# A change to a kernel

A Trainium2 kernel in Tile. Each change is traced through the code before it is run; then its result is given, and at the end why.

## The inputs

From the reference program:

~~~python
D_MODEL = 1024
BATCH = 1
SEQ = 1024
DEPTH = 2
HEAD_DIM = 64
ATTN_HEADS = 8
ATTN_KV_HEADS = 2
ATTN_GROUP = ATTN_HEADS // ATTN_KV_HEADS
WINDOW = 128
ATTN_BLOCK = 128
ROPE_THETA = 10000.0
RET_HEADS = 4
RET_DK = 64
RET_DV = 64
RET_CHUNK = 128
GLA_HEADS = 4
GLA_DK = 32
GLA_DV = 64
GLA_CHUNK = 64
GLA_GATE_RANK = 16
GLA_GATE_NORMALIZER = 16.0
EPS = 1e-6
ATTN_W = ATTN_HEADS * HEAD_DIM
RET_W = RET_HEADS * RET_DV
GLA_W = GLA_HEADS * GLA_DV
D_MIX = ATTN_W + RET_W + GLA_W
IN_SIZES = (
    ATTN_HEADS * HEAD_DIM, ATTN_KV_HEADS * HEAD_DIM, ATTN_KV_HEADS * HEAD_DIM, ATTN_W,
    RET_HEADS * RET_DK, RET_HEADS * RET_DK, RET_HEADS * RET_DV, RET_W,
    GLA_HEADS * GLA_DK, GLA_HEADS * GLA_DK, GLA_HEADS * GLA_DV, GLA_W,
    GLA_GATE_RANK,
)
D_IN = sum(IN_SIZES)
IN_SPLITS = [int(s) for s in np.cumsum(IN_SIZES)[:-1]]
kernel_name = "hymba_style_swa_retention_gla_hybrid"
_drawn_inputs = setup_inputs
def setup_inputs(seed: int = 0) -> dict:
    key = jax.random.key(seed)
    ks = jax.random.split(key, 16)
    f32 = jnp.float32
    x = jax.random.normal(ks[0], (BATCH, SEQ, D_MODEL), f32)
    c = jax.random.normal(ks[1], (BATCH, D_MODEL), f32)
    positions = jnp.broadcast_to(jnp.arange(SEQ, dtype=jnp.int32)[None, :], (BATCH, SEQ))
    w_mod = jax.random.normal(ks[2], (DEPTH, D_MODEL, 3 * D_MODEL), f32) * (0.5 * D_MODEL ** -0.5)
    b_mod = jax.random.normal(ks[3], (DEPTH, 3 * D_MODEL), f32) * 0.01
    pre_norm_gain = 1.0 + 0.02 * jax.random.normal(ks[4], (DEPTH, D_MODEL), f32)
    post_norm_gain = 1.0 + 0.02 * jax.random.normal(ks[5], (DEPTH, D_MODEL), f32)
    w_in = jax.random.normal(ks[6], (DEPTH, D_MODEL, D_IN), f32) * (D_MODEL ** -0.5)
    attn_sinks = 0.5 * jax.random.normal(ks[7], (DEPTH, ATTN_HEADS), f32)
    gla_gate_w = jax.random.normal(ks[8], (DEPTH, GLA_GATE_RANK, GLA_HEADS * GLA_DK), f32) * (GLA_GATE_RANK ** -0.5)
    gla_gate_b = 0.01 * jax.random.normal(ks[9], (DEPTH, GLA_HEADS * GLA_DK), f32)
    gla_norm_gain = 1.0 + 0.02 * jax.random.normal(ks[10], (DEPTH, GLA_DV), f32)
    w_out = jax.random.normal(ks[11], (DEPTH, D_MIX, D_MODEL), f32) * (D_MIX ** -0.5)
    return {"x": x, "c": c, "positions": positions, "w_mod": w_mod, "b_mod": b_mod,
            "pre_norm_gain": pre_norm_gain, "post_norm_gain": post_norm_gain, "w_in": w_in,
            "attn_sinks": attn_sinks, "gla_gate_w": gla_gate_w, "gla_gate_b": gla_gate_b,
            "gla_norm_gain": gla_norm_gain, "w_out": w_out}
def setup_inputs(seed=0):
    import zlib
    import numpy as np
    out = dict(_drawn_inputs(seed))
    spreads = {}
    factors = {'b_mod': 2.88,
     'pre_norm_gain': 3.588,
     'post_norm_gain': 6.445,
     'attn_sinks': 22.73,
     'gla_gate_b': 8.0,
     'gla_norm_gain': 8.0}
    for name, (base, spread) in spreads.items():
        noise = np.random.default_rng([zlib.crc32(name.encode()), seed]).standard_normal(out[name].shape)
        drawn = base * np.exp(spread * noise) if base else spread * noise
        out[name] = __import__('jax').numpy.asarray(drawn.astype(out[name].dtype))
    for name, factor in factors.items():
        out[name] = (out[name] * factor).astype(out[name].dtype)
    return out
~~~

## The kernel

This version passes the check below. Parts that the changes do not touch are left out, as marked.

~~~python
import math
from contextlib import ExitStack
import numpy as np
import concourse.bass as bass
import concourse.tile as tile
from concourse import bass_utils, mybir
from concourse._compat import with_exitstack
F32 = mybir.dt.float32
F32R = mybir.dt.float32r
I32 = mybir.dt.int32
AF = mybir.ActivationFunctionType
ALU = mybir.AluOpType
AX = mybir.AxisListType
P = 128
D = 1024
S = 1024
DEPTH = 2
NT = S // P
NP_ = NT // 2
KT = D // P
EPS = 1e-6
AQ, AK, AV, AG = 0, 512, 640, 768
RQ, RK, RV, RG = 1280, 1536, 1792, 2048
GQ, GK, GV, GG, GA = 2304, 2432, 2560, 2816, 3072
D_IN = 3088
UNITS = [
    ("gg", GG), ("rg", RG),
    ("rq", RQ), ("rk", RK), ("rv", RV),
    ("gqk", GQ), ("gv", GV),
    ("kv", AK), ("aq0", AQ), ("aq1", AQ + 256),
    ("ag0", AG), ("ag1", AG + 256),
# ... lines 32 to 45 left out
for _t, _w in zip(TOK, (0, 2)):
    PLACE.append(dict(gg=_w, rg=5, rq=6, rk=_w, rv=5, gqk=6, gv=_w, kv=5, aq0=6, aq1=_w, ag0=5, ag1=_w,
                      o0=_t[0], o1=_t[1], o2=5, o3=6))
LOG_CLAMP = -24.0
def host_constants():
    f = np.float32
    c = {}
    c["ident"] = np.eye(P, dtype=f)
    i = np.arange(P)
    rope = np.power(f(10000.0), -np.arange(0, 64, 2, dtype=f) / f(64))
    ret = f(1.0) / np.power(f(10000.0), np.arange(32, dtype=f) / f(31))
    freq = np.concatenate([rope, ret]).astype(f)
    c["freq"] = np.broadcast_to(freq, (P, 64)).copy()
    c["causal"] = (i[:, None] <= i[None, :]).astype(f)
# ... lines 60 to 67 stand in the diff
        cdt[64 * (h % 2):64 * (h % 2) + 64, h // 2] = cd[h]
    c["cdt"] = cdt
    c["ones"] = np.ones((P, 4), f)
    r = np.ones((P, 256), f)
    r[:, ::32] = 0.0
    c["rmask"] = r
    c["hmask"] = (i[:, None] // 32 == np.arange(4)[None, :]).astype(f)
# ... lines 75 to 78 left out
def trunk(ctx: ExitStack, tc: tile.TileContext, ins, cst, out):
    nc = tc.nc
    V, A, G, T = nc.vector, nc.scalar, nc.gpsimd, nc.tensor
# ... lines 82 to 84 left out
    cp = ctx.enter_context(tc.tile_pool(name="const", bufs=1))
    bp = ctx.enter_context(tc.tile_pool(name="big", bufs=1))
    gp = ctx.enter_context(tc.tile_pool(name="work", bufs=2))
    ps = ctx.enter_context(tc.tile_pool(name="psum", bufs=3, space=bass.MemoryType.PSUM))
    dr = ctx.enter_context(tc.tile_pool(name="dram", bufs=1, space=bass.MemoryType.DRAM))
    uid = [0]
    def nm(s):
        uid[0] += 1
        return f"{s}_{uid[0]}"
    def t2(dt=F32):
        return gp.tile([P, 512], dt, tag="t2", name=nm("t2"), bufs=B2)
    def t1(dt=F32):
        return gp.tile([P, 256], dt, tag="t1", name=nm("t1"), bufs=B1)
    def stage():
        return gp.tile([P, 512], F32, tag="st", name=nm("st"), bufs=BST)
    def small(w, dt=F32):
        return gp.tile([P, w], dt, tag="sm", name=nm("sm"), bufs=BS)
    def mm():
        return ps.tile([P, 512], F32, tag="mm", name=nm("mm"), bufs=MMB)
    def aux(dt=F32):
        return ps.tile([P, 512], dt, tag="aux", name=nm("aux"), bufs=8 - MMB)
# ... lines 106 to 113 left out
    def eng(k):
        return G if EN[k] == "G" else V
    def copy(k, dst, src):
        if EN[k] == "A":
            A.activation(dst, src, AF.Copy)
        else:
            V.tensor_copy(dst, src)
    def dma(k, dst, src):
        {"S": nc.sync, "A": A, "P": G}[EN[k]].dma_start(dst, src)
    def h4(ap):
        return ap.rearrange("p (h q) -> p h q", h=4)
# ... lines 125 to 127 left out
    def mult(dst, lhsT, rhs, start, stop, cost=None):
        T.matmul(dst, lhsT, rhs, start=start, stop=stop)
        if cost is not None:
            clk[0] += cost
            return
        n = 1
        for d in rhs.shape[1:]:
            n *= d
        c = n / 2400.0
        if rhs.dtype == F32R:
            c = max(c, 0.107 if lhsT.shape[-1] > 64 else 0.055)
        else:
            c = max(4 * c, 0.21 if n > 2 else 0.03)
        clk[0] += c
    def transp(dst, src, idn):
        T.transpose(dst, src, idn)
        clk[0] += 0.056 if src.dtype == F32R else 0.109
    def lat(key, l):
        return L[key + "@1"] if l and key + "@1" in L else L[key]
    def job(gen):
        jobs.append([clk[0], None, gen])
    def flag(name, lat=0.0):
        flags[name] = clk[0] + lat
# ... lines 151 to 165 left out
    def pump():
        moved = True
        while moved:
            moved = False
            for j in list(jobs):
                r = ready(j)
                if r is not None and r <= clk[0]:
                    step(j)
                    moved = True
                    break
    def await_flag(name):
        while name not in flags or flags[name] > clk[0]:
            pump()
# ... lines 179 to 185 left out
    def cload(name, dt=F32, eng=nc.sync):
        a = cst[name]
        t = cp.tile(list(a.shape), dt, name="c_" + name)
        eng.dma_start(t, a)
        return t
    c_nat = small(8)
    nc.sync.dma_start(c_nat, c_in.rearrange("o (p k) -> p (o k)", p=P))
    ident = cload("ident", eng=A)
    ones = cload("ones", eng=A)
    allones = ones[:, 0:1].to_broadcast((P, P))
    pos_i = gp.tile([8, P], I32, tag="t1", name="posi", bufs=B1)
    A.dma_start(pos_i, pos_in.rearrange("o (t p) -> (o t) p", p=P))
    freq = cload("freq", eng=A)
    c_act = cp.tile([P, 8], F32, name="c_act")
    th0 = small(8)
    A.activation(th0, c_nat, AF.Tanh, scale=0.5)
    V.scalar_tensor_tensor(c_act, th0, 1.0, c_nat, ALU.add, ALU.mult)
    V.tensor_scalar(c_act, c_act, 0.5, None, ALU.mult)
    mhalf = cp.tile([P, 4], F32, name="mhalf")
    V.memset(mhalf, -0.5)
    xs = dr.tile([NT, P, D], F32, name="xs")
    mixS = dr.tile([NT, P, 2, KT, P], F32, name="mixS")
    mixF = dr.tile([NT, P, KT, P], F32, name="mixF")
# ... lines 209 to 215 stand in the diff
        rows = t1()[0:16, 0:P]
        eng.dma_start(rows[0:8, :], b_mod[l:l + 1, j * D:(j + 1) * D].rearrange("o (k p) -> (o k) p", p=P))
        eng.dma_start(rows[8:16, :], pre_g[l:l + 1, :].rearrange("o (k p) -> (o k) p", p=P))
        return rows
    def mod_rows_t(rows, pool=aux):
        pr = pool()
        transp(pr[:, 0:16], rows, ident[0:16, 0:16])
# ... lines 223 to 225 left out
    def mod_cols(l, j, hh, pm, rc):
        res = modc[(l, j)]
        ks = slice(4 * hh, 4 * hh + 4)
        if j == 0:
            V.tensor_tensor(res[:, ks], pm[:, 0:4], rc[:, ks], ALU.add)
        else:
            col = small(4)
            V.tensor_tensor(col, pm[:, 0:4], rc[:, ks], ALU.add)
            V.scalar_tensor_tensor(res[:, ks], col, 1.0, rc[:, 8 + 4 * hh:12 + 4 * hh], ALU.add, ALU.mult)
    def mod_tile(l, j):
        modc[(l, j)] = cp.tile([P, KT], F32, name=nm(f"mod{j}"), tag=f"mod{j}")
    def mod_first(rws, between):
# ... lines 238 to 241 left out
        def finish(hh, row, acc):
            pc = mm()
# ... lines 244 to 247 left out
            ks = slice(4 * hh, 4 * hh + 4)
            col = small(4)
            V.tensor_tensor(col, pc[:, 4:8], rc[1][:, ks], ALU.add)
            V.scalar_tensor_tensor(gain[:, ks], col, 1.0, rc[1][:, 8 + 4 * hh:12 + 4 * hh], ALU.add, ALU.mult)
            V.tensor_tensor(shift[:, ks], pc[:, 0:4], rc[0][:, ks], ALU.add)
            flag(("modh", 0, hh), 0.0)
# ... lines 254 to 281 left out
    def mod_third(l, j):
# ... lines 283 to 290 left out
        for hh in range(2):
# ... lines 292 to 296 left out
            for k in range(KT):
# ... lines 298 to 303 left out
                yield lat("mod2", l)
            yield lat("mod3", l)
            pm = aux()
            if j < 2:
# ... lines 308 to 310 left out
                if j == 0:
                    flag(("modh", l, hh), lat("mod4", l))
            else:
                mult(pm, allones, acc, True, True)
                gain = stage()
                nc.sync.dma_start(gain, post_g[l:l + 1, 512 * hh:512 * hh + 512].to_broadcast((P, 512)))
                V.tensor_tensor(res[:, 512 * hh:512 * hh + 512], pm, gain, ALU.mult)
            yield lat("mod5", l)
        flag(("mod", l, j), lat("mod6", l))
    def mod_all(l, js, after=None):
        if after is not None:
            yield (0.0, after)
        for j in js:
            yield from mod_third(l, j)
    sincos = cp.tile([P, NT, 2, 64], F32, name="sincos")
    TWO_PI = 2.0 * math.pi
    def cw_consts(scale):
        rest = TWO_PI
        cs = []
        for _ in range(4):
# ... lines 331 to 333 left out
            cs.append(v)
            rest -= v
        return [v * scale for v in cs]
    MAGIC = 1.5 * 2.0 ** 23
    posr = gp.tile([8, P], F32, tag="t1", name="posr", bufs=B1)
    V.tensor_copy(posr, pos_i)
    pposf = aux()
    transp(pposf[:, 0:8], posr, ident[0:8, 0:8])
    posf = small(8)
# ... lines 343 to 353 stand in the diff
        yield
# ... lines 355 to 366 stand in the diff
        V.tensor_scalar(red, red, PIF, -PIF, ALU.min, ALU.max)
        yield
        rv = red.rearrange("p (t k) -> p t k", t=NT)
        sn, cs = sincos[:, :, 0, :], sincos[:, :, 1, :]
        A.activation(cs, rv, AF.Sin, scale=0.5)
        A.activation(sn, rv, AF.Sin)
        V.scalar_tensor_tensor(cs, cs, -2.0, cs, ALU.mult, ALU.mult)
# ... lines 374 to 392 stand in the diff
    queue, flying = [], []
    def convert():
        conv, st = flying.pop(0)
        conv(*st)
    def loader(l):
        while queue or flying:
            if queue:
# ... lines 400 to 403 left out
                yield lat("ld1", l)
            else:
                convert()
                yield lat("ld2", l)
# ... lines 408 to 417 left out
    def request(l, n, issue, conv):
        queue.append((n, issue, conv))
        if not loading[0]:
            loading[0] = True
            job(loader(l))
    def used(l, name):
        await_flag(("w", l, name))
        return unit(l, name)
    def load(l, name, first=None):
        if l >= DEPTH:
            return
        src = w_out[l] if name[0] == "o" else w_in[l]
        wt = unit(l, name)
        sv = src[ORDER[name]]
        def issue(kc):
            st = stage().rearrange("p (k n) -> p k n", k=2)
            dma("lw", st, sv[:, 2 * kc:2 * kc + 2, :])
            return (st,)
        def conv(kc, st):
            hi, lo = (wt[:, a, 2 * kc:2 * kc + 2, 0:256] for a in range(2))
            if name[0] == "o" and kc == 3:
                A.activation(hi, st, AF.Copy, scale=gnc[:, l:l + 1])
                V.scalar_tensor_tensor(lo, st, gnc[:, l:l + 1], f(hi), ALU.mult, ALU.subtract)
            else:
                if first == 0:
                    A.activation(hi, st, AF.Copy)
                elif first == 1:
                    V.tensor_copy(hi, st)
                else:
                    copy(f"whi{kc}", hi, st)
                e = G if first == 0 or name[0] == "o" and kc == 2 else eng(f"wlo{kc}")
                e.tensor_tensor(lo, st, f(hi), ALU.subtract)
            if kc == 3:
                if name == "gg":
                    gt = wt[:, :, :, 256:272]
                    st = t1()
                    sg = st[:, 0:128].rearrange("p (k n) -> p k n", k=KT)
                    nc.sync.dma_start(sg, w_ga[l])
                    A.activation(gt[:, 0], sg, AF.Copy)
                    V.tensor_tensor(gt[:, 1], sg, f(gt[:, 0]), ALU.subtract)
                flag(("w", l, name))
        for kc in range(KT // 2):
            if first is not None:
                conv(kc, *issue(kc))
            else:
                request(l, 1, lambda kc=kc: issue(kc), lambda st, kc=kc: conv(kc, st))
# ... lines 464 to 479 left out
    def sw_first(name):
        def conv(k, x, y=None):
# ... lines 482 to 489 left out
            if k == 3:
                flag(("sw", name))
# ... lines 492 to 497 left out
    def sw_second():
        drain()
        for k in range(4):
# ... lines 501 to 503 left out
            eng("sd").tensor_tensor(s2, s3, s2, ALU.add)
            sw_split("T2", k, s2, "t2")
# ... lines 506 to 508 left out
            yield L["sw1"]
        for name in ("T2", "T3", "T4"):
            flag(("sw", name))
    PASSES = ((0, 0), (1, 0), (0, 1))
    def accum(dst, lhs_of, rhs_of, ks=range(KT)):
        q = 0
        for a, b in PASSES:
            for k in ks:
                mult(dst, lhs_of(a, k), rhs_of(b, k), q == 0 and ks[0] == 0, q == 3 * len(ks) - 1 and ks[-1] == KT - 1)
                q += 1
                if q % (CHUNK if len(dst.shape) == 2 else CHUNK // 2 + 1) == 0:
                    pump()
    def project(dst, l, t, w, n=256, ks=range(KT)):
        if ks[-1] == KT - 1:
            await_flag(("hT", l, t))
        c = slice((t % 2) * P, (t % 2) * P + P)
        h = hT[(l, t // 2)]
        accum(dst, lambda a, k: h[:, a, k, c], lambda b, k: w[:, b, k, 0:n], ks)
    def project_T(pm, l, hf, w, c):
# ... lines 528 to 536 stand in the diff
        sst = small(1)
        V.tensor_tensor(sst, ss[:, 0:1], ss[:, 1:2], ALU.add)
        return rstd_of(sst, 1, 1.0 / D, EPS)
    hT = {}
    mark = [None] * 4
    eb = []
    def squares(xt, to):
        ss = small(2)
        for j in range(2):
            A.activation(to[j], xt[j], AF.Square, accum_out=ss[:, j:j + 1])
        return ss
    def pre(l, t, xt, early=False, soon=False):
        p, tt = divmod(t, 2)
        if tt == 0:
            hT[(l, p)] = place(TOK[l][p])
        h = hT[(l, p)]
        xn = [t2(), t2()]
        r = rstd2(squares(xt, xn))
        for j in range(2):
            if EN[f"xn{j}"] == "A":
                A.activation(xn[j], xt[j], AF.Copy, scale=r)
            else:
                V.tensor_scalar(xn[j], xt[j], r, None, ALU.mult)
        yield 0.5 if early else L["pf1"] if soon else lat("pre1", l)
        at = {}
        def turn(kt, bank, i):
            at[kt] = bank[:, i * P:(i + 1) * P]
            transp(at[kt], xn[kt // 4][:, kt % 4 * P:(kt % 4 + 1) * P], ident)
# ... lines 565 to 571 left out
        for j in range(2):
            yield (0.0, ("modh", l, j))
            if late:
                with tc.issue_after(mark[2].ins):
                    V.tensor_tensor(*late.pop(), ALU.subtract)
# ... lines 577 to 580 left out
            hf = t2()
            for k in range(4):
                kt = 4 * j + k
                ks = slice(k * P, (k + 1) * P)
# ... lines 585 to 608 left out
    def mix_tile(dt=F32R):
        return gp.tile([P, 2, KT, P], dt, tag="mx", name=nm("mx"), bufs=2)
    rws = [mod_rows(0, 0, A), mod_rows(0, 1, A)]
    xe = {}
    for t in range(2):
        xk = gp.tile([P, D], F32, tag=f"kT{t}", name=nm("xk"), bufs=1)
        xe[t] = [xk[:, 512 * j:512 * j + 512] for j in range(2)]
        load_x(t, xe[t], A)
    xm = mix_tile(F32).rearrange("p a k q -> p (a k q)")
    for t in (2, 3):
        xe[t] = [xm[:, 1024 * (t - 2) + 512 * j:1024 * (t - 2) + 512 * j + 512] for j in range(2)]
    def between(hh, k):
        if hh == 0 and k == -1:
            load(0, "gg", 0)
        elif hh == 0 and k == 3:
            for t in range(2):
                job(pre(0, t, xe[t], True))
            pump()
        elif hh == 0 and k == 5:
            clk[0] += 0.6
            pump()
# ... lines 630 to 632 left out
    with tc.tile_pool(name="first", bufs=1) as wp:
        mod_first(rws, between)
    ap = ctx.enter_context(tc.tile_pool(name="big1", bufs=1))
    arenas.append(ap.tile([P, 4 * SLOT], F32R, name="arena1"))
    with tc.issue_after(mark[0].ins), tc.issue_after(mark[3].ins):
        for t in (2, 3):
            job(pre(0, t, xe[t], soon=True))
        pump()
    with tc.issue_after(mark[0].ins), tc.issue_after(mark[1].ins):
        load(0, "rg", 1)
    for t in range(4, NT):
        job(pre_first(t))
    pump()
    causal = cload("causal")
    mask2 = cload("mask2", I32)
# ... lines 648 to 655 stand in the diff
    with tc.issue_after(mark[3].ins):
        V.tensor_scalar(gnc, gnc, 0.5, None, ALU.mult)
    kv = {}
    gat = []
    def new_ga():
        gat.append(gp.tile([P, NT * P], F32R, tag="kT1", name=nm("gaT"), bufs=1)[:, 0:512])
        G.memset(f(gat[-1]), 1.0)
    stR = cp.tile([P, 2, P], F32, name="stR")
# ... lines 664 to 666 left out
    def gla_tiles():
        for b in range(2):
            z_ = mix_tile(F32).rearrange("p a k q -> p (a k q)")
# ... lines 670 to 678 left out
    nc.sync.dma_start(sinkn, sinks.rearrange("(o a) b -> o (a b)", o=1).to_broadcast((P, 16)))
# ... lines 680 to 683 left out
    gwf = t1()
    G.memset(gwf, 0.0)
    for l in range(DEPTH):
# ... lines 687 to 689 left out
        nc.sync.dma_start(gwf[48:50, c], gb_in[l:l + 1, :].to_broadcast((2, P)))
    gwv = gwf.rearrange("p (l n) -> p l n", l=2)
    G.tensor_copy(gwt, gwv)
    G.tensor_tensor(gwt[32:49], gwv[32:49], f(gwt[32:49]), ALU.subtract)
    def rotary(dst, src, nh, t, kind):
        s4 = src.rearrange("p (h c k) -> p h c k", h=nh, c=2)
        sn = sincos[:, t, 0, kind * 32:kind * 32 + 32]
        cs = sincos[:, t, 1, kind * 32:kind * 32 + 32]
        b = gp.tile([P, 256], F32, tag="tr", name=nm("tr"), bufs=1)
        b4 = b[:, 0:nh * 64].rearrange("p (h c k) -> p h c k", h=nh, c=2)
        d4 = dst.rearrange("p (h c k) -> p h c k", h=nh, c=2)
        V.tensor_tensor(d4, s4, cs.unsqueeze(1).unsqueeze(1).to_broadcast((P, nh, 2, 32)), ALU.mult)
        snb = sn.unsqueeze(1).to_broadcast((P, nh, 32))
        V.tensor_tensor(b4[:, :, 0, :], s4[:, :, 1, :], snb, ALU.mult)
        V.tensor_tensor(b4[:, :, 1, :], s4[:, :, 0, :], snb, ALU.mult)
        V.tensor_tensor(d4[:, :, 0, :], d4[:, :, 0, :], b4[:, :, 0, :], ALU.subtract)
        V.tensor_tensor(d4[:, :, 1, :], d4[:, :, 1, :], b4[:, :, 1, :], ALU.add)
    def new_kv():
        kv.clear()
        kv["kT"] = [gp.tile([P, NT * P], F32R, tag=f"kT{a}", name=nm("kT"), bufs=1) for a in range(2)]
        kv["v"] = {}
    def split(hi, lo, src):
        A.activation(hi, src, AF.Copy)
        V.tensor_tensor(lo, src, f(hi), ALU.subtract)
    def split_later(mq, q, name):
        yield lat("aq6", name[1])
        for j in range(2):
            split(mq[:, 0, j], mq[:, 1, j], q[j])
        flag(name, lat("aq2", name[1]))
    def attn_kv(l, t, pk):
        kr = t1()[:, 0:P]
        v = kv["v"]
        v[t] = gp.tile([P, P], F32, tag="va", name=nm("va"), bufs=VDB)
        A.activation(v[t], pk[:, 128:256], AF.Copy)
        rotary(kr, pk[:, 0:128], 2, t, 0)
        yield lat("kv1", l)
        pt = aux()
# ... lines 727 to 737 stand in the diff
            project_T(pm, l, hf, w_, c * P)
            V.tensor_tensor(u[c], pm, cs, ALU.mult)
            V.tensor_tensor(w[1 - c], pm, sn, ALU.mult)
            pump()
        V.tensor_tensor(u[0], u[0], w[0], ALU.subtract)
        V.tensor_tensor(u[1], u[1], w[1], ALU.add)
        q = w
        for j in range(2):
            A.activation(q[j], u[j], AF.Copy)
            for r in range(2):
                dst, src = 64 * r + 32 * (1 - j), 64 * r + 32 * j
                dma("qst", q[j][dst:dst + 32], u[1 - j][src:src + 32])
        mq = mix_tile().rearrange("p a k q -> p (a k q)").rearrange("p (a j n) -> p a j n", a=2, j=2)
        kv[(hf, g)] = mq
        job(split_later(mq, q, ("q", l, hf, g)))
    def attn_run(l):
        for hf in range(2):
            for g in range(2):
                for t in range(4 * hf, 4 * hf + 4):
                    yield (lat("aq7" if hf else "aq1", l), ("q", l, hf, g))
                    yield (0.0, ("kT", l, t))
                    job(attn_q(l, t, g, kv[(hf, g)]))
    def attn_q(l, t, g, q):
        sm = gp.tile([P, 4, 129], F32, tag="smx", name=nm("smx"), bufs=SMB)
# ... lines 762 to 764 left out
        else:
            vd = gp.tile([P, P], F32, tag="vd", name=nm("vd"), bufs=3)
            G.tensor_tensor(vd, kv["v"][t], kv["v"][t - 1], ALU.subtract)
# ... lines 768 to 770 left out
        for j in range(2):
            qc = slice(P * (t % 4), P * (t % 4) + P)
            for i, (a, b) in enumerate(PASSES):
                for r in range(2):
                    rr = slice(64 * r, 64 * r + 64)
                    mult(pss[r][:, j * n:(j + 1) * n], q[rr, a, j, qc], kv["kT"][b][rr, cols],
# ... lines 777 to 786 left out
        V.tensor_reduce(mx, sm, AX.X, ALU.max, negate=True)
# ... lines 788 to 806 left out
        po = aux()
# ... lines 808 to 829 left out
    def head_norm_gate(l, t, po, gate, scale, eps, kt0):
        sq = t1()
        A.activation(sq, po, AF.Square)
        ss = small(4)
        V.tensor_reduce(ss, h4(sq), AX.X, ALU.add)
        r = rstd_of(ss, 4, scale, eps)
        g1 = t1()
        V.tensor_tensor(h4(g1), h4(po), r.unsqueeze(2).to_broadcast((P, 4, 64)), ALU.mult)
        eng("hng").tensor_tensor(g1, g1, gate, ALU.mult)
        yield lat("hn1", l)
        pt = aux()
        for j in range(2):
            transp(pt[:, j * P:(j + 1) * P], g1[:, j * P:(j + 1) * P], ident)
        store_mix(l, t, kt0, pt[:, 0:256].rearrange("p (k q) -> p k q", k=2), 2)
        flag(("mix", l, t, kt0), lat("hn2", l))
    def silu2(pg):
        th = t1()
        A.activation(th, pg, AF.Tanh, scale=0.5)
        sg = t1()
        V.scalar_tensor_tensor(sg, th, 1.0, pg, ALU.add, ALU.mult)
        return sg
    def gla_logits(l, t, pg, pa):
# ... lines 852 to 860 left out
        pt = aux()
# ... lines 862 to 874 left out
        A.activation(e, e, AF.Exp, scale=-1.0)
        A.activation(e, e, AF.Ln, bias=1.0)
# ... lines 877 to 903 left out
        for s, dst in enumerate((dC[:, 0:64], dC[:, 64:192], dC[:, 192:384], dB[:, 256:512])):
# ... lines 905 to 922 left out
    def gla_core(l, p, qk, vs):
# ... lines 924 to 932 left out
        for s, src in enumerate((dC[:, 0:64], dC[:, 64:192], dC[:, 192:384])):
# ... lines 934 to 944 left out
        pt = aux()
# ... lines 946 to 949 left out
        for c in range(2):
            sp = [aux() for _ in range(4)]
            for s in range(1, 4):
                for h in range(4):
                    r = slice(32 * h, 32 * h + 32)
                    mult(sp[h][:, P + 32 * s:P + 32 * s + 32], kxz[r, s - 1, c],
                         q1[r, P * c + 32 * s:P * c + 32 * s + 32], True, True, 0.054)
            for s in range(4):
                for h in range(4):
                    r = slice(32 * h, 32 * h + 32)
                    dst = sp[h][:, 0:P].rearrange("p (b i) -> p b i", i=32)[:, :, 8 * s:8 * s + 8]
                    mult(dst, kds[s][r, P * c:P * c + P], cb32(ad[:, 0:256])[r, c, :, 8 * s:8 * s + 8],
                         True, True, 0.054)
            for h in range(4):
                A.activation(scz[:, c, h, 32:P], sp[h][:, P + 32:2 * P], AF.Copy)
                V.copy_predicated(scz[:, c, h, :], mask2, sp[h][:, 0:P])
            yield lat("gc3", l)
        yield lat("gc4", l)
        for c in range(2):
            t = 2 * p + c
            v = vs[c]
            if c:
                yield lat("gc6", l)
            if t > 0:
                yield (0.0, ("stG", l, t))
            po = aux()
            if t > 0:
                mult(po[:, 0:256], qb[:, c * P:(c + 1) * P], stG.rearrange("p h d -> p (h d)"), True, False)
            for h in range(4):
                mult(po[:, 64 * h:64 * h + 64], scz[:, c, h], v[:, 64 * h:64 * h + 64],
                     t == 0, t == 0 or h == 3)
            if t < NT - 1:
# ... lines 982 to 985 left out
                V.scalar_tensor_tensor(stC, stC, g[:, c, 24:25], pst[:, 0:64], ALU.mult, ALU.add)
                eng("stx").tensor_tensor(stG, stC.unsqueeze(1).to_broadcast((P, 4, 64)),
                                         hmask.unsqueeze(2).to_broadcast((P, 4, 64)), ALU.mult)
                flag(("stG", l, t + 1), lat("gc5", l))
            job(gla_out(l, t, po[:, 0:256]))
    def gla_out(l, t, po):
# ... lines 992 to 1018 stand in the diff
            V.tensor_tensor(scv[:, c:4:2], sp[c][:, 0:256].rearrange("p (h q) -> p h q", h=2),
                            causal.unsqueeze(1).to_broadcast((P, 2, P)), ALU.mult)
        yield lat("rc3", l)
        if t > 0:
            yield (0.0, ("stR", l, t))
# ... lines 1024 to 1030 stand in the diff
        if t < NT - 1:
            pst = aux()
            for j in range(2):
                mult(pst[:, j * P:(j + 1) * P], k[:, j * P:(j + 1) * P], v[:, j * P:(j + 1) * P], True, True)
            for c in range(2):
                r = slice(64 * c, 64 * c + 64)
                blk = stR[r, :, 64 * c:64 * c + 64]
                V.tensor_tensor(blk, blk, pst[r, 0:256].rearrange("p (j n) -> p j n", j=2)[:, :, 64 * c:64 * c + 64],
                                ALU.add)
            V.tensor_tensor(stR, stR, cdt.unsqueeze(2).to_broadcast((P, 2, P)), ALU.mult)
# ... lines 1041 to 1047 stand in the diff
        accum(pm.rearrange("p (s n) -> p s n", s=2),
              lambda a, k: mixt[:, a, k, :], lambda b, k: both(w0[:, b, k, 0:256], w1[:, b, k, 0:256]))
        A.activation(yg, pm, AF.Square, accum_out=ss[:, nh:nh + 1])
        V.tensor_tensor(yg, pm, modg[l][:, 512 * nh:512 * nh + 512], ALU.mult)
    def y_last(l, mixt, ss, yg):
        s3 = small(3)
        for u in range(2):
            pm = mm()[:, 0:256]
            w = used(l, f"o{2 + u}")
            accum(pm, lambda a, k: mixt[:, a, k, :], lambda b, k: w[:, b, k, 0:256])
            c = slice(256 * u, 256 * u + 256)
            A.activation(yg[:, c], pm, AF.Square, accum_out=s3[:, u:u + 1])
            if u == 0:
                V.tensor_tensor(s3[:, 2:3], ss[:, 0:1], s3[:, 0:1], ALU.add)
# ... lines 1062 to 1065 left out
    def load_mix(l, t):
# ... lines 1067 to 1072 left out
        mixt = mix_tile()
        for a in range(2):
            dma("lmix", f(mixt[:, a]), mixS[t, :, a])
        return mixt
    def finish(l, t, ss, yg, r=None):
        r = rstd2(ss) if r is None else r
        xt = [t2(), t2()]
        for j in range(2):
            sl = slice(512 * j, 512 * j + 512)
            dma("lx", xt[j], x_in[0, t * P:(t + 1) * P, sl] if l == 0 else xs[t, :, sl])
            V.scalar_tensor_tensor(xt[j], yg[j], r, xt[j], ALU.mult, ALU.add)
            dma("sx", out[0, t * P:(t + 1) * P, sl] if l == DEPTH - 1 else xs[t, :, sl], xt[j])
        yield lat("fin1", l)
        if l + 1 < DEPTH:
            yield from pre(l + 1, t, xt)
    def prod(dst, a, name, start=True, stop=True, c=slice(0, 512)):
# ... lines 1089 to 1153 left out
    def last_output(l, load_mix):
        gcol = [modg[l][:, 0:512], modg[l][:, 512:1024]]
        def kept(src=None):
# ... lines 1157 to 1162 left out
        def summed(yg, bank, s, ss, nh, c=slice(0, 512)):
# ... lines 1164 to 1172 left out
        for p in range(PLAIN // 2):
            x, ss, yg = [], [], []
# ... lines 1175 to 1204 left out
        for p in range(PLAIN // 2, NP_):
            cur, nxt = nxt, Pair(l, p + 1) if p + 1 < NP_ else None
            e, o = 2 * p, 2 * p + 1
            ss, yg = {}, {}
# ... lines 1209 to 1267 left out
    def table_job():
        yield L["tb1"]
        for _ in tables():
            yield L["tb2"]
        flag("tables", 2.0)
        yield from tables_T()
    gates_done = [0] * DEPTH
    def layer(l):
        if l == 0:
            job(table_job())
        new_ga()
        def do_gates(name, p):
            w = used(l, name)
            for t in (2 * p, 2 * p + 1):
                pg = mm()
                if name == "gg":
                    project(pg[:, 0:272], l, t, w, 272)
                    job(gla_logits(l, t, pg[:, 0:256], pg[:, 256:272]))
                else:
                    project(pg[:, 0:256], l, t, w)
                    dma("ssr", srS[t], silu2(pg[:, 0:256]))
                pump()
            if p == NP_ - 1:
                load(l, "rk" if name == "gg" else "rv")
            if name == "gg" and p % 2:
                job(gla_log(l, p // 2))
        for n in ((1, 1, 1, 1), (3, 1))[l]:
# ... lines 1295 to 1298 left out
            if l == 0 and p0 == 0:
                load(l, "rq")
            gates_done[l] += n
        job(mod_all(l, (2,)))
        if l + 1 < DEPTH:
            job(mod_all(l + 1, (1, 0), ("mod", l, 2)))
        for p in range(NP_):
            job(gla_decays(l, p))
        G.memset(stR, 0.0)
# ... lines 1308 to 1315 stand in the diff
                    pm = mm()
                    project(pm[:, 0:256], l, t, w)
# ... lines 1318 to 1330 stand in the diff
        vs = {}
        def do_gqk(hf, kk):
            pm = mm()
            project_T(pm, l, hf, used(l, "gqk"), kk * P)
            for p in (2 * hf, 2 * hf + 1):
                if not kk:
                    qks[p] = t2()
                d, x = qks[p][:, 256 * kk:256 * kk + 256], pm[:, 256 * (p % 2):256 * (p % 2) + 256]
                if kk:
                    copy("gk", d, x)
                else:
                    A.activation(d, x, AF.Copy, scale=QSC)
            pump()
            if hf and kk:
                load(l, "aq0")
        def do_gv(p):
            for t in (2 * p, 2 * p + 1):
                pm = mm()
                project(pm[:, 0:256], l, t, used(l, "gv"))
                vs[t] = t1()
                copy("gv", vs[t], pm[:, 0:256])
                if t % 2:
                    job(gla_core(l, p, qks[p], (vs[t - 1], vs[t])))
                pump()
            if p == NP_ - 1:
                load(l, "aq1")
        def do_kv(p):
            if p == 0:
                new_kv()
            for t in (2 * p, 2 * p + 1):
                pk = mm()
                project(pk[:, 0:256], l, t, used(l, "kv"))
                job(attn_kv(l, t, pk))
                pump()
# ... lines 1365 to 1406 left out
        for hf in range(2):
# ... lines 1408 to 1415 left out
        for hf in range(2):
# ... lines 1417 to 1427 left out
            if not hf:
# ... lines 1429 to 1431 left out
                else:
                    load(l, "o0")
                    load(l, "o1")
# ... lines 1435 to 1439 left out
        for t in range(NT - 2):
            mx[t + 1] = load_mix(l, t + 1)
            ss = small(2)
            yg = [t2(), t2()]
            for nh in range(2):
                y_half(l, t, nh, mx[t], ss, yg[nh])
            job(finish(l, t, ss, yg))
            pump()
        hold = {}
        for t in range(NT - 2, NT):
            if t + 1 < NT:
                mx[t + 1] = load_mix(l, t + 1)
            hold[t] = (mx[t], small(2), [t2(), t2()])
            y_half(l, t, 0, hold[t][0], hold[t][1], hold[t][2][0])
        load(l + 1, "gg")
        for t in range(NT - 2, NT):
            r = None
            if t == NT - 1:
# ... lines 1458 to 1460 left out
            job(finish(l, t, hold[t][1], hold[t][2], r))
            pump()
        load(l + 1, "rg")
        load(l + 1, "rq")
    for l in range(DEPTH):
        layer(l)
    while jobs:
        clk[0] = max(clk[0], min(r for r in map(ready, jobs) if r is not None))
# ... lines 1469 to 1475 stand in the diff
FIN = 1
_INS = ["x", "c", "positions", "w_mod", "b_mod", "pre_norm_gain", "post_norm_gain", "w_in", "attn_sinks",
        "gla_gate_w", "gla_gate_b", "gla_norm_gain", "w_out", "w_ga", "w_last"]
def kernel(**inputs):
    import concourse.bacc as _bacc
    nc = _bacc.Bacc("TRN2", target_bir_lowering=False, num_devices=1)
    arrays, ins, cst = {}, {}, {}
# ... lines 1483 to 1488 stand in the diff
    w_out = np.asarray(inputs["w_out"])[:, orows, :]
    def blocks(a, starts, n):
        return np.stack([a[:, :, c:c + n].reshape(-1, KT, P, n).transpose(0, 2, 1, 3) for c in starts], 1)
    inputs["w_in"] = blocks(w_in, [c for _, c in UNITS[:NIN]], 256)
    inputs["w_ga"] = blocks(w_in, [GA], 16)[:, 0]
    inputs["w_out"] = blocks(w_out, [c for _, c in UNITS[NIN:]], 256)[:DEPTH - 1]
    inputs["w_last"] = w_out[DEPTH - 1].reshape(KT, P, 2, 512).transpose(2, 0, 1, 3)
    inputs["w_mod"] = np.asarray(inputs["w_mod"]).reshape(DEPTH, P, KT, 3, 2, 512).transpose(0, 3, 4, 1, 2, 5)
    for name in _INS:
        a = np.ascontiguousarray(inputs[name])
        arrays[f"in_{name}_dram"] = a
        ins[name] = nc.dram_tensor(f"in_{name}_dram", a.shape, mybir.dt.from_np(a.dtype), kind="ExternalInput").ap()
    for name in CNAMES:
        a = np.ascontiguousarray(CONSTS[name])
# ... lines 1503 to 1509 stand in the diff
    return r.results[0]["out_0_dram"]
~~~

## The check

Each version is built for the chip and then run in the instruction-level simulator with its race detector on. The run must end, and the outputs must be finite and agree with the reference within bounds. A version can fail by a data race, a semaphore race, a deadlock, NaN or inf, wrong values, a read of memory that it has not written, or a refusal by the build. The simulator fills memory that was never written with NaN and refuses most reads of bytes that still belong to an earlier tile. Tile gives a tile its slot at its first write; tiles of one tag take their slots in the order in which the code first writes them, while other ready work may be reordered; a deadlock over slots is found when the kernel is built. The race detector takes semaphore waits and drains, with what follows from them, as order. Queue order serves between TensorE's matmuls and transposes, except in the row-tile case below; on another engine it does not order a compute instruction's write after an earlier compute instruction's read, whatever the distance. It also counts as data races, when nothing orders them, two engines on one PSUM bank and 32-partition quadrant, reads included; two matmuls from different row tiles of one tiling mode into one bank and quadrant; and two Pool instructions in which different Q7 cores both read or both write the same 16 partitions, the cores being counted from each operand's start partition. A wait on an engine's compute instruction covers its earlier compute instructions. Most reads of SBUF or PSUM bytes last written under another tensor's name are refused, padding included.

## Change 1, to the kernel above

~~~diff
--- before.py
+++ after.py
@@ -60,8 +60,8 @@
     c["mask2"] = ((i[:, None] <= i[None, :]) & (i[:, None] // 32 == i[None, :] // 32)).astype(np.int32)
     c["curmask"] = (i[:, None] >= i[None, :]).astype(np.int32)
     gam = 1.0 - 2.0 ** (-5.0 - np.arange(4, dtype=np.float64))
-    c["qdec"] = (gam[None, :] ** (i[:, None] + 1.0)).astype(f)
-    c["kdec"] = (0.125 * gam[None, :] ** (-(i[:, None] + 1.0))).astype(f)
+    c["reps"] = (4.0 * EPS * gam[None, :] ** (-2.0 * (i[:, None] + 1.0))).astype(f)
+    c["vdec"] = (gam[None, :] ** (-(i[:, None] + 1.0))).astype(f)
     cd = (gam ** 128.0)
     cdt = np.zeros((P, 2), f)
     for h in range(4):
@@ -209,7 +209,7 @@
     aoS = dr.tile([NT, P, 4, P], F32, name="aoS")
     sgS = dr.tile([NT, P, 256], F32, name="sgS")
     srS = dr.tile([NT, P, 256], F32, name="srS")
-    tabS = dr.tile([NP_, P, 2, 256], F32, name="tabS")
+    tabS = dr.tile([P, S], F32, name="tabS")
     modc = {}
     modg = {}
     def mod_rows(l, j, eng=nc.sync):
@@ -343,11 +343,11 @@
     V.tensor_copy(posf, pposf[:, 0:8])
     def tables():
         PIF = float(np.nextafter(np.float32(math.pi), np.float32(0)))
-        ang = t2()
+        tmp = mix_tile(F32).rearrange("p a k q -> p (a k q)").rearrange("p (i n) -> p i n", i=4)
+        ang, nn, n2, red = (tmp[:, i] for i in range(4))
         V.tensor_tensor(ang.rearrange("p (t k) -> p t k", t=NT), posf.unsqueeze(2).to_broadcast((P, NT, 64)),
                         freq.unsqueeze(1).to_broadcast((P, NT, 64)), ALU.mult)
         yield
-        nn = t2()
         V.tensor_scalar(nn, ang, 1.0 / (TWO_PI * 4096.0), MAGIC, ALU.mult, ALU.add)
         yield
         V.tensor_scalar(nn, nn, MAGIC, None, ALU.subtract)
@@ -355,12 +355,10 @@
         for cv in cw_consts(4096.0):
             V.scalar_tensor_tensor(ang, nn, -cv, ang, ALU.mult, ALU.add)
             yield
-        n2 = t2()
         V.tensor_scalar(n2, ang, 1.0 / TWO_PI, MAGIC, ALU.mult, ALU.add)
         yield
         V.tensor_scalar(n2, n2, MAGIC, None, ALU.subtract)
         yield
-        red = t2()
         for i, cv in enumerate(cw_consts(1.0)):
             V.scalar_tensor_tensor(red, n2, -cv, red if i else ang, ALU.mult, ALU.add)
             yield
@@ -374,19 +372,14 @@
         yield
         V.tensor_scalar(cs, cs, 1.0, None, ALU.add)
     def tables_T():
-        for p in range(NP_):
-            yield L["tt1"]
-            rep_ = t2()
-            V.tensor_copy(rep_.rearrange("p (s t h k) -> p s t h k", s=2, t=2, h=4),
-                          sincos[:, 2 * p:2 * p + 2, :, 0:32].rearrange("p t s k -> p s t k").unsqueeze(3)
-                          .to_broadcast((P, 2, 2, 4, 32)))
-            yield L["tt2"]
+        for i in range(2):
+            yield L["tt1"] if i == 0 else L["tt2"]
             pt = aux()
-            for i in range(4):
-                transp(pt[:, i * P:(i + 1) * P], rep_[:, i * P:(i + 1) * P], ident)
+            for t in range(4):
+                transp(pt[:, t * P:(t + 1) * P], sincos[:, 4 * i + t].rearrange("p s k -> p (s k)"), ident)
             tb = t2()
             A.activation(tb, pt, AF.Copy, scale=0.125)
-            nc.sync.dma_start(tabS[p], tb.rearrange("p (s n) -> p s n", s=2))
+            nc.sync.dma_start(tabS[:, 512 * i:512 * i + 512], tb)
     gnc = cp.tile([P, DEPTH], F32, name="gnc")
     def unit(l, name):
         return place(PLACE[l][name])
@@ -528,9 +521,15 @@
         h0, h1 = hT[(l, 2 * hf)], hT[(l, 2 * hf + 1)]
         accum(pm.rearrange("p (s n) -> p s n", s=2), lambda a, k: w[:, a, k, c:c + P],
               lambda b, k: both(h0[:, b, k, :], h1[:, b, k, :]))
+    def project_P(pm, l, p, w, c):
+        h = hT[(l, p)]
+        accum(pm, lambda a, k: w[:, a, k, c:c + P], lambda b, k: h[:, b, k, :])
     def rstd_of(ss, w, scale, eps):
         r = small(w)
-        V.tensor_scalar(r, ss, scale, eps, ALU.mult, ALU.add)
+        if isinstance(eps, float):
+            V.tensor_scalar(r, ss, scale, eps, ALU.mult, ALU.add)
+        else:
+            V.scalar_tensor_tensor(r, ss, scale, eps, ALU.mult, ALU.add)
         G.tensor_tensor(r, r, mhalf[:, :w], ALU.pow)
         return r
     def rstd2(ss):
@@ -648,8 +647,8 @@
     curmask = cload("curmask", I32)
     rmask = cload("rmask")
     hmask = cload("hmask")
-    qdec = cload("qdec")
-    kdec = cload("kdec")
+    reps = cload("reps")
+    vdec = cload("vdec")
     cdt = cload("cdt")
     for r in range(2):
         nc.sync.dma_start(gnc[64 * r:64 * r + 64], gn_in.rearrange("l k -> k l"))
@@ -727,11 +726,13 @@
         transp(pt[:, 0:P], kr, ident)
         split(kv["kT"][0][:, t * P:(t + 1) * P], kv["kT"][1][:, t * P:(t + 1) * P], pt[:, 0:P])
         flag(("kT", l, t), lat("kv2", l))
+    def tab_load(d, r, c, n):
+        for h in range(4):
+            nc.sync.dma_start(d[32 * h:32 * h + 32], tabS[r:r + 32, c:c + n])
     def attn_rot(l, hf, g, w_):
         sn, cs = t2(), t2()
         for s, d in ((0, sn), (1, cs)):
-            nc.sync.dma_start(d.rearrange("p (s n) -> p s n", s=2),
-                              tabS[2 * hf:2 * hf + 2, :, s, :].rearrange("s p n -> p s n"))
+            tab_load(d, 64 * s, 512 * hf, 512)
         u, w = [t2(), t2()], [t2(), t2()]
         for c in range(2):
             pm = mm()
@@ -992,27 +993,52 @@
         gate = t1()
         dma("lsg", gate, sgS[t])
         yield from head_norm_gate(l, t, po, gate, 1.0 / 64.0, EPS, 6)
-    def ret_rot(t, src, dec_):
+    def ret_q(l, p, w):
+        tab = t2()
+        for i in range(2):
+            tab_load(tab[:, 256 * i:256 * i + 256], 64 * i + 32, 256 * p, 256)
+        pm = mm()
+        for c in range(2):
+            project_P(pm[:, 256 * c:256 * c + 256], l, p, w, c * P)
+        def two(x):
+            return x.rearrange("p (c n) -> p c n", c=2)
+        sn, cs = (tab[:, 256 * i:256 * i + 256].unsqueeze(1).to_broadcast((P, 2, 256)) for i in range(2))
+        u, x = t2(), t2()
+        V.tensor_tensor(two(u), two(pm), cs, ALU.mult)
+        V.tensor_tensor(two(x), two(pm), sn, ALU.mult)
+        V.tensor_tensor(u[:, 0:256], u[:, 0:256], x[:, 256:512], ALU.subtract)
+        V.tensor_tensor(u[:, 256:512], u[:, 256:512], x[:, 0:256], ALU.add)
+        if p % 2 == 0:
+            rqT[0] = gp.tile([P, NT * P], F32, tag=f"kT{p // 2}", name=nm("rq"), bufs=1)
+        q = rqT[0][:, 512 * (p % 2):512 * (p % 2) + 512]
+        A.activation(q, u, AF.Copy)
+        q, u = two(q), two(u)
+        for j in range(2):
+            for r in range(2):
+                dst, src = 64 * r + 32 * (1 - j), 64 * r + 32 * j
+                dma("qst", q[dst:dst + 32, j], u[src:src + 32, 1 - j])
+        flag(("rq", l, p), L["rq1"])
+        return q
+    rqT = [None]
+    def ret_k(t, src):
         r = t1()
         rotary(r, src, 4, t, 1)
-        eng("rdec").tensor_tensor(h4(r), h4(r), dec_.unsqueeze(2).to_broadcast((P, 4, 64)), ALU.mult)
         return r
     def ret_core(l, t, q, k, v):
         yield lat("rc1", l)
         pt = aux()
         for j in range(2):
-            transp(pt[:, j * P:(j + 1) * P], q[:, j * P:(j + 1) * P], ident)
-            transp(pt[:, (2 + j) * P:(3 + j) * P], k[:, j * P:(j + 1) * P], ident)
-        tt_ = t2()
-        qT = tt_[:, 0:256]
-        kTt = tt_[:, 256:512]
-        copy("rT", tt_, pt)
+            transp(pt[:, j * P:(j + 1) * P], k[:, j * P:(j + 1) * P], ident)
+        kTt = t1()
+        copy("rT", kTt, pt[:, 0:256])
+        yield (0.0, ("rq", l, t // 2))
+        qT = q[:, :, P * (t % 2):P * (t % 2) + P]
         yield lat("rc2", l)
         sp = [aux(), aux()]
         for h in range(4):
             r = slice(64 * (h % 2), 64 * (h % 2) + 64)
             c = slice((h // 2) * P, (h // 2) * P + P)
-            mult(sp[h % 2][:, c], kTt[r, c], qT[r, c], True, True)
+            mult(sp[h % 2][:, c], kTt[r, c], qT[r, h // 2], True, True)
         sc = t2()
         scv = h4(sc)
         for c in range(2):
@@ -1024,7 +1050,7 @@
         po = aux()
         for j in range(2):
             if t > 0:
-                mult(po[:, j * P:(j + 1) * P], qT[:, j * P:(j + 1) * P], stR[:, j, :], True, False)
+                mult(po[:, j * P:(j + 1) * P], qT[:, j], stR[:, j, :], True, False)
             for h in (2 * j, 2 * j + 1):
                 mult(po[:, 64 * h:64 * h + 64], sc[:, h * P:(h + 1) * P], v[:, 64 * h:64 * h + 64],
                      t == 0, t == 0 or h % 2 == 1)
@@ -1041,7 +1067,7 @@
             flag(("stR", l, t + 1), lat("rc4", l))
         sg = t1()
         dma("lsr", sg, srS[t])
-        yield from head_norm_gate(l, t, po[:, 0:256], sg, 4.0 / 64.0, 4.0 * EPS, 4)
+        yield from head_norm_gate(l, t, po[:, 0:256], sg, 4.0 / 64.0, reps, 4)
     def y_half(l, t, nh, mixt, ss, yg):
         pm = mm()
         w0, w1 = used(l, f"o{2 * nh}"), used(l, f"o{2 * nh + 1}")
@@ -1308,8 +1334,12 @@
         await_flag("tables")
         for p in range(NP_):
             last = p == NP_ - 1
-            rr = {}
-            for name in ("rq", "rk", "rv"):
+            q = ret_q(l, p, used(l, "rq"))
+            pump()
+            if last:
+                load(l, "gqk")
+            ks = {}
+            for name in ("rk", "rv"):
                 w = used(l, name)
                 for tt in range(2):
                     t = 2 * p + tt
@@ -1318,13 +1348,13 @@
                     src = pm[:, 0:256]
                     if name == "rv":
                         v = t1()
-                        copy("rv", v, src)
-                        job(ret_core(l, t, rr[("rq", tt)], rr[("rk", tt)], v))
+                        V.tensor_tensor(h4(v), h4(src), vdec.unsqueeze(2).to_broadcast((P, 4, 64)), ALU.mult)
+                        job(ret_core(l, t, q, ks[tt], v))
                     else:
-                        rr[(name, tt)] = ret_rot(t, src, qdec if name == "rq" else kdec)
+                        ks[tt] = ret_k(t, src)
                     pump()
                 if last:
-                    load(l, {"rq": "gqk", "rk": "gv", "rv": "kv"}[name])
+                    load(l, {"rk": "gv", "rv": "kv"}[name])
         G.memset(stC, 0.0)
         gla_tiles()
         qks = {}
@@ -1469,7 +1499,7 @@
         pump()
 B2, B1, BS, BST, MMB, SMB = 10, 8, 11, 5, 3, 3
 EN = {"shw0": "V", "shw1": "A", "shw2": "A", "shw3": "A", "slw0": "V", "slw1": "G", "slw2": "V", "slw3": "G", "sht2": "A", "sht3": "A", "sht4": "A", "slt2": "V", "slt3": "G", "slt4": "G", "sd": "V", "mh0": "A", "mh1": "A", "mh2": "A", "mh3": "A", "mf": "A", "ms0": "V", "ms1": "V", "ms2": "V", "ms3": "V", "yg0": "V", "yg1": "V", "ml0": "V", "ml1": "V", "ml2": "V", "ml3": "V", "mod0": "A", "mod1": "V", "qst": "S", "smh": "S", "sml": "S", "sm0": "S", "sm1": "S", "lao": "S", "sao": "S", "lmix": "S", "ssg": "S", "lsg": "S", "ssr": "S", "lsr": "S", "lx": "S", "sx": "A", "lw": "S", "lwm": "S", "whi0": "V", "whi1": "A", "whi2": "A", "whi3": "A", "wlo0": "V", "wlo1": "V", "wlo2": "V", "wlo3": "G", "xn0": "V", "xn1": "V", "hlo0": "V", "hlo1": "V", "rot0": "V", "rot1": "V", "rdec": "V", "kslo": "V", "qslo": "V", "vlo": "G", "kT": "A", "qT": "A", "sprev": "A", "pn": "G", "pf0": "A", "aoc": "A", "hng": "V", "mh": "A", "gso": "V", "mg": "V", "mgl": "V", "rT": "A", "rv": "A", "gv": "A", "gk": "A", "ak0": "V", "ak1": "V", "ak2": "V", "ak3": "V", "kd0": "G", "kd1": "G", "kd2": "G", "kx1": "G", "kx2": "G", "kx3": "V", "kx4": "V", "qb": "G", "stx": "V"}
-L = {"sw1": 0.4, "ld1": 1.2, "ld2": 1.2, "ld1@1": 1.2, "ld2@1": 1.27, "swW00": 0.0, "swT1": 0.0, "swW11": 0.4, "swW10": 0.5, "tt1": 8.0, "tt2": 1.75, "tb1": 24.5, "tb2": 0.75, "pf3": 13.2, "pf1": 6.35, "pf2": 4.16, "mod1": 4.6, "mod2": 4.0, "mod3": 13.29, "mod4": 7.04, "mod5": 3.36, "mod6": 9.04, "pre1": 7.44, "kv1": 3.1, "kv2": 2.11, "aq1": 6.0, "aq7": 6.0, "ag1": 5.44, "aq2": 2.4, "aq6": 5.2, "aq3": 10.21, "aq4": 7.36, "aq5": 3.6, "hn1": 8.93, "hn2": 2.85, "gz1": 11.18, "gz2": 8.13, "gl1": 2.76, "gd3": 15.9, "gc1": 0.62, "gc2": 1.94, "gc3": 1.33, "gc4": 0.87, "gc6": 0.86, "gc5": 1.14, "rc1": 0.8, "rc2": 1.09, "rc3": 5.87, "rc4": 2.51, "fin1": 7.28, "lay1": 1.13, "gc4@1": 0.93, "mod2@1": 4.0, "mod3@1": 15.1, "mod5@1": 3.36, "mod6@1": 4.11, "pre1@1": 7.44, "kv1@1": 2.79, "kv2@1": 5.28, "aq1@1": 4.8, "aq7@1": 5.28, "ag1@1": 6.25, "aq2@1": 0.82, "aq6@1": 6.0, "aq3@1": 10.9, "aq4@1": 4.4, "aq5@1": 5.15, "hn1@1": 8.12, "hn2@1": 2.85, "gz1@1": 15.91, "gz2@1": 10.94, "gl1@1": 4.6, "gd3@1": 15.9, "gc1@1": 0.48, "gc2@1": 1.94, "gc3@1": 1.33, "gc6@1": 0.86, "gc5@1": 1.04, "rc1@1": 0.37, "rc2@1": 0.84, "rc3@1": 1.9, "rc4@1": 2.79, "fin1@1": 4.28, "lay1@1": 1.7}
+L = {"sw1": 0.4, "ld1": 1.2, "ld2": 1.2, "ld1@1": 1.2, "ld2@1": 1.27, "swW00": 0.0, "swT1": 0.0, "swW11": 0.4, "swW10": 0.5, "tt1": 5.0, "tt2": 2.0, "tb1": 14.0, "tb2": 0.75, "rq1": 6.5, "pf3": 13.2, "pf1": 6.35, "pf2": 4.16, "mod1": 4.6, "mod2": 4.0, "mod3": 13.29, "mod4": 7.04, "mod5": 3.36, "mod6": 9.04, "pre1": 7.44, "kv1": 3.1, "kv2": 2.11, "aq1": 6.0, "aq7": 6.0, "ag1": 5.44, "aq2": 2.4, "aq6": 5.2, "aq3": 10.21, "aq4": 7.36, "aq5": 3.6, "hn1": 8.93, "hn2": 2.85, "gz1": 11.18, "gz2": 8.13, "gl1": 2.76, "gd3": 15.9, "gc1": 0.62, "gc2": 1.94, "gc3": 1.33, "gc4": 0.87, "gc6": 0.86, "gc5": 1.14, "rc1": 0.8, "rc2": 1.09, "rc3": 5.87, "rc4": 2.51, "fin1": 7.28, "lay1": 1.13, "gc4@1": 0.93, "mod2@1": 4.0, "mod3@1": 15.1, "mod5@1": 3.36, "mod6@1": 4.11, "pre1@1": 7.44, "kv1@1": 2.79, "kv2@1": 5.28, "aq1@1": 4.8, "aq7@1": 5.28, "ag1@1": 6.25, "aq2@1": 0.82, "aq6@1": 6.0, "aq3@1": 10.9, "aq4@1": 4.4, "aq5@1": 5.15, "hn1@1": 8.12, "hn2@1": 2.85, "gz1@1": 15.91, "gz2@1": 10.94, "gl1@1": 4.6, "gd3@1": 15.9, "gc1@1": 0.48, "gc2@1": 1.94, "gc3@1": 1.33, "gc6@1": 0.86, "gc5@1": 1.04, "rc1@1": 0.37, "rc2@1": 0.84, "rc3@1": 1.9, "rc4@1": 2.79, "fin1@1": 4.28, "lay1@1": 1.7}
 CHUNK = 7
 LAG = 2
 VDB = 8
@@ -1483,6 +1513,7 @@
     heads = np.arange(512).reshape(2, 4, 64).transpose(1, 0, 2).reshape(-1)
     icols, orows = np.arange(D_IN), np.arange(D)
     icols[AG:AG + 512], orows[0:512] = AG + heads, heads
+    icols[RQ:RQ + 256] = RQ + np.arange(256).reshape(2, 2, 2, 32).transpose(2, 1, 0, 3).reshape(-1)
     icols[AQ:AQ + 512] = AQ + np.arange(512).reshape(2, 2, 2, 2, 32).transpose(1, 3, 0, 2, 4).reshape(-1)
     inputs = dict(inputs)
     w_in = np.asarray(inputs["w_in"])[:, :, icols]
@@ -1503,7 +1534,7 @@
         arrays[f"cst_{name}_dram"] = a
         cst[name] = nc.dram_tensor(f"cst_{name}_dram", a.shape, mybir.dt.from_np(a.dtype), kind="ExternalInput").ap()
     out = nc.dram_tensor("out_0_dram", (1, S, D), F32, kind="ExternalOutput").ap()
-    with tile.TileContext(nc, schedule_with_timeline_sim=True) as tc:
+    with tile.TileContext(nc) as tc:
         with tc.manual_schedule(engines={mybir.EngineType.PE}):
             trunk(tc, ins, cst, out)
     r = bass_utils.run_bass_kernel_spmd(nc, [arrays], core_ids=[0])
~~~

### Trace

1. The hunks.
- Constants: `qdec`, `kdec` become `reps`, `vdec`, both [128,4].
- `tabS`: DRAM [4,128,2,256] becomes [128,1024].
- `tables`: four `t2` tiles become quarters of one `mx` tile (tag `mx`, bufs 2).
- `tables_T`: two rounds of four transposes, each into one `aux` bank, stored in `tabS[:, 512*i:...]`.
- `project_P` is new, and `rstd_of` accepts a tile as `eps`.
- `tab_load`: four 32-row DMAs; `attn_rot` uses it.
- `ret_q`: one `mm` bank, three `t2`, and tags `kT0`/`kT1`, with flag `("rq", l, p)`.
- `ret_k`, `ret_core`: k alone is transposed, `kTt` is a `t1`, and q comes already transposed.
- `head_norm_gate` receives `reps`; v is scaled by `vdec`.
- Host: `icols[RQ:...]` is permuted. `L` has new times. `TileContext(nc)` loses its scheduling argument.

2. Decay algebra. Before, q carried gam^(i+1) and k carried 0.125·gam^-(j+1). Now v carries gam^-(j+1), and 0.125 comes through `scale=0.125` on the table copy. The output of row i is therefore the old one divided by gam^(i+1). The norm computes (4/64·Σo² + 4·EPS·gam^(-2(i+1)))^-0.5, which is the old factor times gam^(i+1), so the product is unchanged. The state sums kᵀ(v·vdec), equal to the old sum without the 0.125, which q now supplies. The largest vdec is (32/31)^128, about 58, so nothing overflows. Values agree.

3. Column order of q. `reshape(2,2,2,32)` indexes (j, r, half, k), and `transpose(2,1,0,3)` gives column 128·half + 64r + 32j + k. So `pm[:, 256*c:...]` holds half c at row 64r+32j+k. `u[:, 0:256]` is x0·cos − x1·sin, and `u[:, 256:512]` is x1·cos + x0·sin.
`ret_core` needs `q[64r+32·half+k, j]`. For half = j the copy `A.activation(q, u, AF.Copy)` already sits right. For half = 1−j it needs `u[64r+32j, 1-j]` at row 64r+32(1−j). The code has `dst, src = 64 * r + 32 * (1 - j), 64 * r + 32 * j`. With j=0, r=1: dst 96, src 64, half 1, as wanted. This matches the transposed k, whose block j has head 2j in rows 0–63.

4. Table rows. `sincos[:, 4*i+t]` is [128,2,64], so the transpose puts row 64s+k against tokens. Sine rope rows are 0–31 and cosine rope 64–95, and `tab_load(d, 64 * s, ...)` takes those. Retention frequencies are k = 32..63, so the rows start at 64i+32. Columns 256p and 512hf are token offsets. Four copies fill 128 partitions.

5. Could `ret_q(0, 0)` be traced before `tabS` is written? `flag("tables", 2.0)` comes before `yield from tables_T()`, so the flag covers `sincos` only. If the read came first in the trace, the DRAM would be unwritten.
Times from layer start: `tb1` 14.0, then 14 yields of 0.75, so at least 24.5. Pumps occur every 7 matmuls, 0.749 for 256 columns, just below 0.75, so some steps slip by a pump; around 29 to 32 is reasonable for the flag. `tt1` puts the first half 5 later, about 34 to 37, and the second 2 after that.
The layer's own work before `await_flag("tables")` is sixteen `project` calls. Each has 24 matmuls: eight at about 2.72 and eight at 2.57, about 42 together. The `pre_first` transposes and other jobs add to `clk[0]`. So both halves are very likely traced before the first `tab_load`, and p=0 needs only the first. Ordering after that follows the tracked DRAM dependency. The margin is a few microseconds and no flag enforces it. Likely closed, but not strictly.

6. The `mx` slots. `xm` was first, `tmp` is second, and the two `z_` of `gla_tiles` come after retention. `tmp` takes the second slot and its last read is the sine activations, long before `gla_tiles`. Four 512-column quarters equal 2048 elements, the tile's size. It closes.

7. Does `rqT` on `kT0`/`kT1` collide? p=0 takes `kT0`, whose earlier holder is `xk` in layer 0, read by `pre` long before, and the layer-0 keys in layer 1. p=2 takes `kT1`, held by `gaT`. If a matmul reading `gaT` were traced after p=2's matmuls, the write of q would wait on TensorE, whose order is fixed, and the build would deadlock.
The last `gaT` users are jobs started at the gg gate of p=3. After that come rg for p=3 (5.1), retention p=0 and p=1 (15.4 each) and the p=2 projection (5.1), about 41. The largest printed gate times in layer 1 are 15.91 + 10.94 + 4.6, about 31.5. The bodies of `gla_logits` and `gla_log` are left out, so which tile each stage reads cannot be confirmed. No printed line shows a late read.

8. `kT` for attention follows the `rqT` tiles. Its first writes are in `attn_kv`, behind the gqk and gv projections unless the left-out loop orders them otherwise. The last `ret_core` reads q after `rc3` and the `stR` flag. Nothing printed places that read after the key write.

9. PSUM in `ret_q`. Two groups share one `mm` bank: the first ends its 24 matmuls before the second's `start`. The Trainium skill's PSUM page says `first_mm` clears bits over the bank, not data, so columns 0–255 survive. VectorE reads only after both. `sp[h % 2]` still separates row tiles 0 and 64 into two banks.

10. Operands. `V.tensor_tensor(two(pm), cs)` and `h4(src)` with `vdec` have one PSUM input each, which the PSUM page requires. `reps` is [128,4], like `ss`. `kTt`, q and `stR` are all F32. In `project_P` the rhs is `h[:, b, k, :]`, while the gate unit from the same `place` reaches column 272. Is it 272 wide? `project_T` passes the same slice for n=256 per half, and `y_half` slices explicitly before the same `both`, which suggests `both` does not cut. `place` and `both` are left out; the printed use fits 256.

11. Flags and slots. `("rq", l, p)` is set before any `ret_core` of that pair exists, and `L["rq1"]` exists. `project_P` omits the wait on `hT`, but every tile was projected in the gate loops, so those flags have been met. `load(l, "gqk")` follows the last `ret_q`, and both sit in slot 6. The `t1` load per tile is k, v, `kTt` against q, k, v before; `t2` gains only the short-lived `tab`, `u`, `x`.

12. DMAs into q. `A.activation` writes all of q, then `dma("qst", ...)` overwrites 32-row blocks of it. Same tile, so Tile orders the pair by semaphore, and the matmuls wait for both. The second pair writes columns 512–1023 of the tile while the first is read: disjoint.

13. Dropping the timeline-simulation argument alters the order of engines other than TensorE, but dependencies still bind; what the builder does beyond that is unknown.

14. Weighing. The algebra, permutation and table rows agree exactly. The riskiest access is the first `tab_load` from `tabS`, held behind its writer by the sixteen gate projections against `"tb1": 14.0` and `"tt1": 5.0`; next is the reuse of `kT1`, which could deadlock. Neither shows a failure, so the forecast is a pass.

Verdict before the run: it passes the check (chance of passing: 76 in 100).

### Result

The version was refused by the build.

~~~text
AssertionError: matmul output free dimension mismatch: expected 272 (rhs free dimension), but got 256
  line 1002, in ret_q: project_P(pm[:, 256 * c:256 * c + 256], l, p, w, c * P)
  line 526, in project_P: accum(pm, lambda a, k: w[:, a, k, c:c + P], lambda b, k: h[:, b, k, :])
  line 510, in accum: mult(dst, lhs_of(a, k), rhs_of(b, k), q == 0 and ks[0] == 0, q == 3 * len(ks) - 1 and ks[-1] == KT - 1)
  line 129, in mult: T.matmul(dst, lhsT, rhs, start=start, stop=stop)
~~~

## Trying a fix

Step 10 found this fault and then let it go: it asked whether `h[:, b, k, :]` in `project_P` is 272 wide. The message says yes: rhs 272, output `pm[:, 256 * c:256 * c + 256]` 256. Step 10's comfort, `both` not cutting, fails. The repair must cut the rhs to two tiles' 256 tokens.

~~~diff
--- before.py
+++ after.py
@@ -524,5 +524,5 @@
     def project_P(pm, l, p, w, c):
         h = hT[(l, p)]
-        accum(pm, lambda a, k: w[:, a, k, c:c + P], lambda b, k: h[:, b, k, :])
+        accum(pm, lambda a, k: w[:, a, k, c:c + P], lambda b, k: h[:, b, k, 0:2 * P])
     def rstd_of(ss, w, scale, eps):
         r = small(w)
~~~

With `0:2 * P` the rhs has 256 columns, which are the two tiles that `project` reads at `(t % 2) * P`, so output and operand agree. The build stopped at the second `ret_q`, so later faults may be hidden: the margin between `tables_T` and the first `tab_load`, the reuse of `kT0` and `kT1` by `rqT`, and the slots of `t1`. None shows a failure in the printed lines, but the left-out lines keep the forecast moderate. Chance of passing: 72 in 100.

The patched version passed the check.

The run confirms that cutting the moving operand to 256 columns cures the fault for the check, and that none of the hidden risks named in the forecast fails there; the patched version was not run on a chip. The patch gives up no part of the change and adds no order. It drops only 16 columns past the pair's tokens.

## Why change 1 failed

The rule comes from the message: outside the FP8 DoubleRow mode, a matmul's output must have the free size of its moving operand, and a bare `:` takes the whole last dimension of the view, not the part that holds data.

The width comes from the shared arena: `hT[(l, p)] = place(TOK[l][p])` and `unit` returns `place(PLACE[l][name])`, so token and weight views come from one function, and the unit `gg` needs columns `256:272`. Before the change the retention projections went through `project`, which cuts both operands.

On a chip. The build refuses this version, so no program exists and nothing reaches a chip.

The trace in hindsight. Step 10 went wrong where it closed with "the printed use fits 256". That speaks of the tokens stored, while the slice `:` takes the view's width. The printed code pointed to the answer: `gt = wt[:, :, :, 256:272]` is a slice of a `place` view, `hT` comes from the same `place`, and `PLACE` puts `o0=_t[0]` on the token slots of `TOK`. The step also held that `project_T` and `y_half` suggest "`both` does not cut", which is false: `project_T` hands `both` uncut `hT` views, and its output halves have 256 columns, so `both` must yield 256 per half. `project_P` does not go through it.

Step 5 miscounts: `tables()` has 15 yields, not 14 (ang, nn, its subtraction, four, two, four, clip, double-angle product), so the flag is set at 25.25 at the earliest instead of 24.5, and its own 2.0 comes on top. The verdict does not turn on this.

Step 7 overstates one case. A matmul that reads `gaT` after the matmuls of p=2 makes the write of q wait, but it deadlocks only if something that TensorE must issue before that matmul depends on the write.

To carry over. When a new matmul takes a tile from a shared slot with a bare `:`, compare the view's full width, which is at least what its widest user reaches, with the output slice; what the current data fills does not set the operand's shape.
